# A change to a kernel

A Trainium2 kernel in raw Bass. Each change is traced through the code before it is run; then its result is given, and at the end why.

## The inputs

From the reference program:

~~~python
D_MODEL = 1024
BATCH = 1
SEQ = 256
DEPTH = 1
N_META = 16
RET_HEADS = 8
RET_QK_DIM = 128
RET_V_DIM = 128
RET_CHUNK = 128
ROPE_BASE = 10000.0
LRU_WIDTH = D_MODEL
LRU_BLOCKS = 4
LRU_BLOCK = LRU_WIDTH // LRU_BLOCKS
CONV_WIDTH = 4
LRU_C = 8.0
FFN_HIDDEN = ((8 * D_MODEL // 3 + 255) // 256) * 256
RET_QK = RET_HEADS * RET_QK_DIM
RET_V = RET_HEADS * RET_V_DIM
IN_COLS = 2 * RET_QK + 2 * RET_V + 2 * LRU_WIDTH + 2 * D_MODEL
NORM_EPS = 1e-6
CHUNK = 64
D_MIX = D_MODEL
D_MLSTM = D_MIX // 2
N_MLSTM_HEADS = 4
DH_MLSTM = D_MLSTM // N_MLSTM_HEADS
CONV_W = 4
D_GMLP = D_MIX - D_MLSTM
N_GMLP_GROUPS = 8
DG_GMLP = D_GMLP // N_GMLP_GROUPS
GMLP_BLOCK = 128
D_IN = 4 * D_MLSTM + 2 * N_MLSTM_HEADS + 2 * D_GMLP
N_EXPERT_GROUPS = 4
EXPERTS_PER_GROUP = 8
N_EXPERTS = N_EXPERT_GROUPS * EXPERTS_PER_GROUP
TOP_K = 2
D_FF_EXPERT = 512
MOE_BLOCK = 128
EPS = 1e-6
_drawn_inputs = setup_inputs
def setup_inputs(seed=0):
    out = dict(first_inputs(seed))
    for name, value in second_inputs(seed + 1).items():
        if name != "x":
            out[name + "_2"] = value
    return out
def setup_inputs(seed=0):
    import zlib
    import numpy as np
    out = dict(_drawn_inputs(seed))
    spreads = {}
    factors = {'lru_ba': 64.0,
     'lru_bx': 44.841,
     'b_igate_2': 64.0,
     'g_mlstm_out_2': 12.014,
     'g_gmlp_v_2': 49.28,
     'b_spatial_2': 64.0,
     'g_gmlp_out_2': 11.611,
     'b_router_group_2': 48.812,
     'b_router_expert_2': 24.703,
     'final_g_2': 8.382,
     'ffn_norm_w': 2.741,
     'norm2_g_2': 7.123}
    for name, (base, spread) in spreads.items():
        noise = np.random.default_rng([zlib.crc32(name.encode()), seed]).standard_normal(out[name].shape)
        drawn = base * np.exp(spread * noise) if base else spread * noise
        out[name] = __import__('jax').numpy.asarray(drawn.astype(out[name].dtype))
    for name, factor in factors.items():
        out[name] = (out[name] * factor).astype(out[name].dtype)
    return out
~~~

## The kernel

This version passes the check below. Parts that the changes do not touch are left out, as marked.

~~~python
from contextlib import ExitStack
import numpy as np
import concourse.bass as bass
from concourse import mybir
F32 = mybir.dt.float32
F32R = mybir.dt.float32r
ALU = mybir.AluOpType
ACT = mybir.ActivationFunctionType
AX = mybir.AxisListType
P = 128
D = 1024
KT = D // P
T = 256
NM = 16
# ... lines 15 to 21 left out
NS = 3
CAP = 64
NFIX = 4
PAIRS = (20, 16)
RSZ = 2200
NREG = 10
# ... lines 28 to 30 left out
ROWS2 = [("b_spatial_2", 8), ("g_mlstm_out_2", 4), ("g_gmlp_out_2", 4), ("final_norm_w", 8)]
def tables():
# ... lines 33 to 55 left out
    own = (np.arange(NE) < NFIX).astype(f)
    pl[:, 256:288] = own
    pl[:, 288:320] = own * CAP * np.arange(NE)
    pl[:, 320:352] = CAP * NFIX - CAP * own
# ... lines 60 to 62 left out
    above[:NFIX, 0] = BIG
    pl[:, 896:1024] = above.reshape(1, 128)
    blocks = np.tile(np.arange(40, dtype=f) - NFIX, (1, 1))
# ... lines 66 to 69 left out
class Tally:
    def __init__(self, sem):
        self.sem, self.n = sem, 0
# ... lines 73 to 121 left out
def build(nc, io, out):
    with ExitStack() as ctx:
        def sb(name, shape, dt=F32):
            return ctx.enter_context(nc.sbuf_tensor(name, shape, dt))
        def sem(name):
            return ctx.enter_context(nc.semaphore(name))
        ring = sb("ring", [P, NS, 4096])
        R = sb("R", [P, NREG, RSZ])
        xm = R[0:NM, 3, 0:1024]
        RB = sb("RB", [P, TT])
        par = sb("par", [P, 168])
        ident = sb("ident", [P, P])
        desc = R[:, 0, 2048:2112]
        wif = R[:, 0, 2112:2176].rearrange("p (k n) -> p k n", k=KT)
        wr = sb("wr", [P, KT, 36])
        rb = sb("rb", [P, 36])
        bif = sb("bif", [4, 2])
        sml = R[:, 5, 2048:2176]
        psum = [ctx.enter_context(nc.psum_tensor(f"pb{i}", [P, 512], F32)) for i in range(8)]
        with ExitStack() as cut:
            def sbr(name, shape):
                return cut.enter_context(nc.sbuf_tensor(name, shape, F32R))
            wh, wl = sbr("wh", [P, NW, 1024]), sbr("wl", [P, NW, 1024])
            ah, al = sbr("ah", [P, KT, TT]), sbr("al", [P, KT, TT])
            bh, bl = sbr("bh", [P, KT, T]), sbr("bl", [P, KT, T])
# ... lines 147 to 153 stand in the diff
        c1 = sb("c1", [P, 16])
        eid = sb("eid", [1, 40], mybir.dt.int32)
        live = sb("live", [1, 40], mybir.dt.int32)
        flag = sb("flag", [P, 1], mybir.dt.int32)
        def reg(i, cols=None, n=None):
            v = R[:, i, :]
            return v[:, 0:cols].rearrange("p (a b) -> p a b", a=n) if n else v
        def flat(v):
            return v.rearrange("p a b -> p (a b)")
        X = reg(0, 2048, 2)
        XC = X.rearrange("p t (h c) -> p t h c", h=2)
        prow = [R[:, 9, 0:128], R[:, 9, 128:256], R[:, 9, 256:384]]
        w_lru = R[:, 6:8, :].rearrange("p a b -> p (a b)")[:, 0:4096].rearrange("p (a g k n) -> p a g k n", a=2, g=4, k=2)
        XS = reg(2, 2048, 2)
        xsm = R[0:NM, 5, 0:1024]
        square = flat(st[:, 2:4, :])
        lruT = R[:, 4, 0:8 * 275].rearrange("p (a b) -> p a b", a=8)
        rotC, rotS = st[:, 0, 0:TT], st[:, 1, 0:TT]
        vm = st[0:NM, 2:4, :].rearrange("p a b -> p (a b)")
        cT, rT, iT = reg(3, 8 * TT, 8), reg(8, 8 * TT, 8), reg(9, 8 * TT, 8)
        aT, tT = reg(4, 8 * TT, 8), reg(2, 8 * TT, 8)
        dec = reg(7)[:, 0:H1 * TT].rearrange("p (a b) -> p a b", a=H1)
        kT, qT, V = reg(1, 8 * TT, 8), reg(6, 2048, 8), reg(5, 2048, 2)
        O, GR, GA, GB = reg(4, 2048, 2), reg(8, 2048, 2), reg(5, 2048, 2), reg(2, 2048, 2)
        LG = reg(3, 2048, 8)
        ssq = sml[:, 48:64].rearrange("p (t h) -> p t h", t=2)
        zf = iT[:, :, NM:TT]
# ... lines 181 to 187 stand in the diff
        VE = R[:, 6, 0:2 * 4 * 132].rearrange("p (t h d) -> p t h d", t=2, h=4)
        SO, UG = reg(7, 1024, 2), R[:, 7, 1024:2048].rearrange("p (a b) -> p a b", a=2)
        VG = reg(1, 1024, 2)
        gif = sml[:, 112:128].rearrange("p (t c) -> p t c", t=2)
        acol = sml[:, 64:80].rearrange("p (t x h) -> p t x h", t=2, x=2)
        WS = R[:, 3, 0:1024].rearrange("p (g t) -> p g t", g=8)
        Y = reg(2, 2048, 2)
        yss, vss, gss = sml[:, 80:88], sml[:, 88:90], sml[:, 90:106]
        tab, c40 = R[:, 6, 1024:2048], R[0:1, 6, 2048:2088]
        xT = R[:, 3, 0:2048].rearrange("p (k t) -> p k t", k=8)
        XH = flat(al)[:, 0:2048].rearrange("p (a k q) -> p a k q", a=2, k=KT)
        XL = flat(bh).rearrange("p (a k q) -> p a k q", a=2, k=KT)
        X8 = X.rearrange("p a (q k) -> p a k q", k=KT)
        U, ONE, OWN, OWN64, START, ONE32, IOTA, ABOVE = (tab[:, a:b] for a, b in (
            (0, 128), (128, 256), (256, 288), (288, 320), (320, 352), (352, 384), (384, 896), (896, 1024)))
        def rows(j):
            v = R[0:4, 9, 1024:2048] if j < 4 else R[0:4, 6, 1056:2080]
            return v.rearrange("p (j t) -> p j t", j=4)[:, j % 4, :]
        def gates2(i):
            return tmpb[:, i - 1, :]
# ... lines 208 to 210 left out
        for page, names in enumerate((ROWS0, ROWS1, ROWS2)):
            PAGE.append(sum(n for _, _, _, n in cuts))
            at = 0
            for name, n in names:
                col[name] = PAGE[page] + at
                cuts.append((name, page, at, n))
                at += n
        assert PAGE == [0, 8, P]
        n_page2 = at
        first_cut, cuts = cuts[0], cuts[1:]
        def pc(name, i=0):
            return par[:, col[name] + i:col[name] + i + 1]
        col["both_norms"] = P + n_page2
        g2rows = par[:, P + n_page2 + KT:P + n_page2 + 2 * KT]
        def par_rows(name):
            axes = ("a", "a b", "a b c")[len(io[name].shape) - 1]
# ... lines 227 to 234 stand in the diff
        s_sq, s_nv, s_np, s_xs, s_nt, s_nh, s_nl = (sem(n) for n in (
            "squares", "mean", "rstd", "x_scaled", "x_turned", "x_hi", "x_lo"))
        s_hi, s_lo, s_mm = sem("w_hi"), sem("w_lo"), sem("w_products")
        s_ea, s_ev = sem("out_by_act"), sem("out_by_dve")
        s_conv, s_gm, s_gate = (sem(n) for n in ("conv", "gate_products", "gates"))
        s_rbc, s_rbt, s_rb = (sem(n) for n in ("scales_wide", "scales_turned", "scales_rows"))
        s_sa, s_sc, s_sqr = sem("scan_act"), sem("scan_dve"), sem("scan_sqrt")
        s_qk = sem("qkT")
        s_hs, s_hd, s_ho, s_hc = (sem(n) for n in ("head_scores", "head_decayed", "head_out", "head_copied"))
        s_zg, s_zm, s_zh, s_zl = (sem(n) for n in ("z_gelu", "z_product", "z_hi", "z_lo"))
        s_on, s_op, s_og = sem("o_mean"), sem("o_rstd"), sem("o_gated")
        s_gt, s_gh, s_gl = sem("go_turned"), sem("go_hi"), sem("go_lo")
        s_m, s_mt, s_mh, s_ml = sem("mixed"), sem("mixed_turned"), sem("mixed_hi"), sem("mixed_lo")
        s_ft, s_fh, s_fl, s_h2 = (sem(n) for n in ("hidden_turned", "hidden_hi", "hidden_lo", "residual"))
        s_f1, s_f1a, s_f1p = sem("final_dve"), sem("final_squares"), sem("final_rstd")
        s_dn, s_xh, s_xl = sem("down_half"), sem("x_normed_hi"), sem("x_normed_lo")
        s_w8h, s_w8l, s_gif, s_gia = sem("if_hi"), sem("if_lo"), sem("if_products"), sem("if_copied")
        s_qt, s_qc, s_cq, s_cs = sem("qk_turned"), sem("qk_copied"), sem("qk_conv"), sem("qk_silu")
        s_ra, s_rd, s_rc, s_rr = sem("rows_act"), sem("rows_dve"), sem("rows_turned"), sem("rows_columns")
        s_wt, s_ws = sem("ws_turned"), sem("ws_masked")
        s_ms, s_md, s_me, s_mo, s_my = (sem(n) for n in ("m_scores", "m_weights", "m_exp", "m_out", "m_scaled"))
        s_vs, s_vn, s_vp, s_sp, s_gy = (sem(n) for n in ("vg_squares", "vg_dve", "vg_rstd", "spatial", "gated"))
        s_y, s_yp, s_yt, s_yh, s_yl = (sem(n) for n in ("y_dve", "y_rstd", "y_turned", "y_hi", "y_lo"))
        s_one = sem("ones")
        s_lg, s_rt_d, s_rt_a, s_rk = sem("logits"), sem("route_dve"), sem("route_act"), sem("ranks")
        s_sel, s_gx, s_xga, s_xgd = sem("selected"), sem("gathered"), sem("gather_act"), sem("gather_dve")
        s_ch, s_sg, s_hp, s_htp, s_ht = (sem(n) for n in ("chunk_used", "silu", "hidden", "hid_turned", "hidT"))
        s_ypa, s_ypd, s_cb, s_sw, s_swp, s_swt = (sem(n) for n in (
            "down_act", "down_dve", "combined", "sel_weights", "sel_turned", "swT"))
        s_pg, s_rx, s_rw, s_cf = (sem(n) for n in ("weight_positions", "route_exp_in", "route_weights", "route_flag"))
        s_eid, s_ln, s_lp, s_la = sem("block_experts"), sem("last_dve"), sem("last_rstd"), sem("last_squares")
# ... lines 266 to 295 left out
            for i, b, x in zip(tiles, banks or tiles, by):
                if x in "AD":
                    n_out[x] += 1
                    OUT[name, i] = ((s_ea if x == "A" else s_ev), n_out[x])
                if banks:
                    PRIOR[name, i] = OUT.get(user.get(b))
                    user[b] = (name, i)
        def pieces_of(name):
            return PIECES[NAMES.index(name)]
# ... lines 305 to 318 stand in the diff
        def halves(p, NQ):
            return p in (0, NQ - 1)
        def chunk_view(m):
            return slot_view(chunk_slot(m)).rearrange("p j (k n) -> p j k n", k=4 if m % 6 < 4 else 2)
        def chunk_row(m, kk):
            v = slot_view(chunk_slot(m))
            if m % 6 < 4:
                return v[:, kk // 4, kk % 4 * 512:kk % 4 * 512 + 512]
            return v[:, kk // 2, kk % 2 * 1024:kk % 2 * 1024 + 1024]
        def chunk_here(m, NQ):
            s = chunk_slot(m)
            dense = len([i for i in range(1, N0) if i % NS == s]) if s < NS else 0
            loads = sum(2 if halves(x // 6, NQ) else 1 for x in range(m + 1) if chunk_slot(x) == s)
            return s_ring[s], 16 * dense + 16 * loads
        def chunk_source(m):
            p, x = divmod(m, 6)
            if x < 4:
                return io[("w_gate_2", "w_up_2")[x % 2]][0], p, 8, 4 * (x // 2), 4
            return io["w_down_2"][0], p, 4, 2 * (x - 4), 2
        def whole_source(m):
            x = m % 6
            return io[("w_gate_2", "w_up_2", "w_down_2")[x // 2]][0], x % 2
# ... lines 341 to 350 stand in the diff
        def ring_piece(c):
            i, k, kn, _ = pieces[c]
            if NAMES[i] in COLUMNS:
                return ring_view(i)[:, :, k * P:(k + 1) * P]
            return ring_view(i)[:, k:k + kn, :]
        def cut_view(t, c):
            _, _, kn, n = pieces[c]
            return t[:, c % NW, 0:kn * n].rearrange("p (k n) -> p k n", k=kn)
        def sync(e):
# ... lines 360 to 368 left out
            for name, page, at, n in cuts[1::2]:
                e.dma_start(prow[page][at:at + n, :], par_rows(name)).then_inc(s_par, 16)
            for i, (w, k0, kn, c0, n) in enumerate(chunks):
                if i == 0:
                    continue
                if i >= NS:
                    e.wait_ge(s_lo, PIECES[i - NS][-1] + 1)
                src = w[k0 * P:(k0 + kn) * P, c0:c0 + n].rearrange("(k p) n -> p k n", p=P)
                e.dma_start(ring_view(i), src).then_inc(s_ring[i % NS], 16)
            def fixed(m, NQ):
                if not halves(m // 6, NQ):
                    w, j = whole_source(m)
                    e.dma_start(whole_run(m), whole_rows(w[m // 6 * 2 + j], m, 8 if m % 6 < 4 else 4)).then_inc(
                        s_ring[chunk_slot(m)], 16)
                    return
                w, p, per, k0, kn = chunk_source(m)
                for j in range(2):
                    v = w[2 * p + j].rearrange("(p k) n -> p k n", k=per)[:, k0:k0 + kn, :]
                    e.dma_start(chunk_view(m)[:, j], v).then_inc(s_ring[chunk_slot(m)], 16)
            e.wait_ge(s_lo, PIECES[N0 - 3][-1] + 1)
            fixed(0, PAIRS[0])
            e.wait_ge(s_y, N_YN)
            fixed(1, PAIRS[0])
            fixed(2, PAIRS[0])
            e.wait_ge(s_lo, PIECES[N0 - 2][-1] + 1)
            fixed(3, PAIRS[0])
            e.wait_ge(s_lo, PIECES[N0 - 1][-1] + 1)
            fixed(4, PAIRS[0])
# ... lines 397 to 413 stand in the diff
                    if halves(p, NQ):
                        for j in range(2):
                            v = w[bass.ds(which[j], 1)].rearrange("a (p k) n -> p (a k) n", k=per)[:, k0:k0 + kn, :]
                            e.dma_start(chunk_view(m)[:, j], v, cond=used[j] == 1, cond_hint=True).then_inc(
                                s_ring[chunk_slot(m)], 16)
                        continue
                    w, j = whole_source(m)
# ... lines 421 to 426 stand in the diff
                e.wait_ge(s_out, 32)
            e.wait_ge(s_cf, 2)
            over = e.value_load(flag[0:1, 0:1], min_val=0, max_val=1)
            with e.If(over == 1):
                experts(PAIRS[0])
            with e.Else():
                experts(PAIRS[1])
        def gpsimd(e):
            def power(v, m=P):
# ... lines 436 to 445 left out
            for dst, src in (
# ... lines 447 to 450 left out
                    (rb[:, 0:4], io["b_router_group_2"].partition_broadcast(P)[:, 0, :]),
                    (rb[:, 4:36], io["b_router_expert_2"].partition_broadcast(P)[:, 0, :]),
                    (bif[:, 0:1], io["b_igate_2"].rearrange("a h -> h a")),
                    (bif[:, 1:2], io["b_fgate_2"].rearrange("a h -> h a")),
                    (g2rows, io["norm2_g_2"].rearrange("a (p k) -> p (a k)", k=KT))):
                e.dma_start(dst, src).then_inc(s_c, 16)
            e.wait_ge(s_gm, 16)
            e.dma_start(reg(7)[:, 0:H1 * TT], io["dec"]).then_inc(s_dec, 16)
            e.wait_ge(s_on, 1)
            power(sml[:, 48:64]).then_inc(s_op, 1)
            e.wait_ge(s_nv, 4)
            power(sml[:, 1:3]).then_inc(s_np, 1)
# ... lines 463 to 470 stand in the diff
            e.wait_ge(s_f1, 6)
            power(sml[:, 1:3]).then_inc(s_f1p, 1)
            e.wait_ge(s_vn, 1)
            power(vss).then_inc(s_vp, 1)
            e.wait_ge(s_y, 3)
            power(gss).then_inc(s_yp, 1)
            e.wait_ge(s_y, 9)
            power(yss).then_inc(s_yp, 1)
            e.wait_ge(s_y, N_YN)
            e.dma_start(tab, io["place"]).then_inc(s_c3, 16)
            e.dma_start(c40, io["blocks"]).then_inc(s_c3, 16)
# ... lines 482 to 493 left out
        def tensor(e):
# ... lines 495 to 519 left out
            def columns(name, q, x):
                c, b = pieces_of(name)[q], PROJ[NAMES.index(name)][2][q]
                a, at = (0, 0) if name[0] == "k" or name[:3] == "lru" else (NM, 256 * (q % 2) if name[0] == "q" else 0)
                h, l = cut_view(wh, c), cut_view(wl, c)
                o = psum[b][:, at:at + TT - a]
# ... lines 525 to 536 left out
            def norm_turn():
                for k in range(KT):
# ... lines 539 to 544 left out
                    at = 0
                    for i in range(3):
                        m = SPAN[i][1]
                        src = (xm if i == 0 else X[:, i - 1, :])[:, k * P:(k + 1) * P]
                        t = turn(psum[3 + k % 5][:, at:at + m], src, m)
                        at += m
# ... lines 551 to 584 left out
            def values(h):
# ... lines 586 to 592 left out
                e.matmul(psum[b][:, 0:P], tmpb[:, s, 0:128], V[:, 0, hv], start=False, stop=True)
                e.matmul(psum[b][:, P:2 * P], st[0:NM, s, P:2 * P], vm[:, hv], start=True, stop=False)
                e.matmul(psum[b][:, P:2 * P], tmpb[:, s, 128:256], V[:, 0, hv], start=False, stop=False)
                e.matmul(psum[b][:, P:2 * P], tmpb[:, s, 256:384], V[:, 1, hv], start=False, stop=True).then_inc(s_ho, 1)
            e.wait_ge(s_nl, 8)
            for q in range(4):
# ... lines 599 to 603 left out
                if q == 2:
                    e.wait_ge(s_rbc, 3)
                    for i in range(3):
                        a, m = SPAN[i]
                        t = turn(psum[6][:, a:a + m], tmpb[0:m, 0, i * P:(i + 1) * P], m)
# ... lines 609 to 685 left out
            def x_turn(name, j0, banks):
                for i in (1, 2):
                    e.wait_ge(*OUT[name, i])
                turn4(banks[0], X, j0).then_inc(s_nt, 2)
                turn4(banks[1], X, j0 + 2).then_inc(s_nt, 2)
# ... lines 691 to 748 left out
            turn4(2, X, 0).then_inc(s_nt, 2)
            turn4(6, X, 2).then_inc(s_nt, 2)
            e.wait_ge(s_h2, 4)
            turn4(5, X, 4).then_inc(s_nt, 2)
            turn4(7, X, 6).then_inc(s_nt, 2)
# ... lines 754 to 768 left out
                if g == 3:
                    e.wait_ge(s_qc, 1)
                turn4((5, 6, 7, 5)[g], QK, 2 * g).then_inc(s_qt, 1)
            def gate_rows():
                e.wait_ge(s_gia, 1)
                for x in range(2):
                    for i in range(2):
                        t = turn(psum[2][0:4, x * 256 + i * P:x * 256 + (i + 1) * P], gif[:, i, 4 * x:4 * x + 4], P)
                t.then_inc(s_rc, 1)
# ... lines 778 to 784 stand in the diff
                t.then_inc(s_rc, 1)
            def ws_turn(half):
                e.wait_ge(s_spa, 16)
                if half == 0:
                    e.wait_ge(s_qc, 4)
                b = 6 + half
                for g in range(4):
                    t = turn(psum[b][:, g * P:(g + 1) * P], wsp[:, 4 * half + g, :], P)
                t.then_inc(s_wt, 1)
# ... lines 794 to 803 left out
            def m_values(h):
                s, b = h % 2, 6 + h % 2
                w = tmpb[:, s, :]
# ... lines 807 to 885 left out
            t.then_inc(s_lg, 1)
            CH = st[:, 0, :].rearrange("p (a i n) -> p a i n", a=8, i=2)[:, 6]
            e.wait_ge(s_rt_d, N_CH)
            e.wait_ge(s_c3, 32)
            e.matmul(psum[1][:, 32:96].rearrange("p (a n) -> p a n", a=2), ONE,
                     CH[:, 0:1, :].broadcast_to([P, 2, 32]), start=True, stop=False)
# ... lines 892 to 894 left out
            def experts(NQ):
                SEL, SELT, WCOL, XG, YH, YL, SW, HP, HT = expert_tiles()
                NG = NQ // 2
# ... lines 898 to 915 left out
                def weights_turn(g):
                    e.wait_ge(s_sw, 4 * g + 4)
                    e.wait_ge(s_hp, 2 * g + 1)
                    for c in range(2):
                        for i in range(2):
                            t = turn(psum[1][:, (2 * c + i) * P:(2 * c + i + 1) * P], SW[:, i, c * P:(c + 1) * P], P)
                    t.then_inc(s_swp, 1)
                def products(m, b):
# ... lines 924 to 926 left out
                    e.wait_ge(*chunk_here(m, NQ))
# ... lines 928 to 933 left out
                    t.then_inc(s_ch, 1)
                def whole(p, x, b):
                    g, off = p // 2, (p % 2) * P
                    for j in range(2):
                        e.wait_ge(*chunk_here(6 * p + 2 * x + j, NQ))
# ... lines 939 to 943 left out
                    t.then_inc(s_ch, 2)
                def whole_down(p, more):
                    e.wait_ge(s_ht, p + 1)
                    for j in range(2):
                        e.wait_ge(*chunk_here(6 * p + 4 + j, NQ))
                    for n in range(2):
# ... lines 950 to 953 left out
                        for kk in range(4):
                            for j in range(2):
                                t = e.matmul(psum[3 - n][64 * j:64 * j + 64, :], HT[:, kk, 64 * j:64 * j + 64],
                                             chunk_row(6 * p + 4 + j, kk)[:, 512 * n:512 * n + 512], start=kk == 0,
                                             stop=kk == 3)
                    t.then_inc(s_ch, 2)
                def hidden_turn(p):
                    e.wait_ge(s_hp, p + 1)
# ... lines 962 to 965 left out
                    for k in range(4):
                        t = turn(psum[3][:, k * P:(k + 1) * P], HP[:, k::4], P)
# ... lines 968 to 976 left out
                def last_down(p):
                    e.wait_ge(s_ht, p + 1)
                    e.wait_ge(s_ypd, 2 * p)
                    for n in range(2):
                        for c in range(2):
                            w = chunk_view(6 * p + 4 + c)
                            if n == 0:
                                e.wait_ge(*chunk_here(6 * p + 4 + c, NQ))
                            for k in range(2):
                                kk = 2 * c + k
                                for j in range(2):
                                    t = e.matmul(psum[3 - n][64 * j:64 * j + 64, :], HT[:, kk, 64 * j:64 * j + 64],
                                                 w[:, j, k, 512 * n:512 * n + 512], start=kk == 0, stop=kk == 3)
                        t.then_inc(s_ch, 1)
# ... lines 991 to 997 left out
                def down(p, more):
                    e.wait_ge(s_ht, p + 1)
                    for c in range(2):
                        m = 6 * p + 4 + c
                        w = chunk_view(m)
                        e.wait_ge(*chunk_here(m, NQ))
                        for n in range(2):
# ... lines 1005 to 1009 left out
                            for k in range(2):
                                kk = 2 * c + k
                                for j in range(2):
                                    t = e.matmul(psum[3 - n][64 * j:64 * j + 64, :], HT[:, kk, 64 * j:64 * j + 64],
                                                 w[:, j, k, 512 * n:512 * n + 512], start=kk == 0, stop=kk == 3)
                        t.then_inc(s_ch, 1)
                e.wait_ge(s_rt_d, N_POS)
                e.wait_ge(s_xl, 2)
                for p in range(NQ):
                    g = p // 2 + 1
                    more = g < NG
                    if p:
                        e.wait_ge(s_hp, p)
                    if not halves(p, NQ):
# ... lines 1024 to 1027 left out
                    for h in range(2) if halves(p, NQ) else ():
# ... lines 1029 to 1047 left out
                        down(p, more)
                    elif p < NQ - 1:
                        whole_down(p, more)
                    else:
                        last_down(p)
            e.wait_ge(s_cf, 2)
            over = e.value_load(flag[0:1, 0:1], min_val=0, max_val=1)
            with e.If(over == 1):
                experts(PAIRS[0])
# ... lines 1057 to 1066 stand in the diff
            def total(src, dst, m=P, w=D):
                return e.activation(square[0:m, 0:w], src, ACT.Square, accum_out=dst)
            state = [0]
            def hi():
                c = state[0]
                if c == len(pieces):
                    return
                state[0] += 1
                i, k, kn, n = pieces[c]
# ... lines 1076 to 1095 left out
            for name, page, at, n in cuts[0::2]:
                e.dma_start(prow[page][at:at + n, :], par_rows(name)).then_inc(s_par, 16)
# ... lines 1098 to 1105 left out
            for i in range(3):
# ... lines 1107 to 1112 left out
                total(xm if i == 0 else X[:, i - 1, :], sml[0:m, i:i + 1], m).then_inc(s_sq, 1)
# ... lines 1114 to 1192 left out
            gate_out("gr0", GR, 0, ACT.Silu, True)
# ... lines 1194 to 1197 left out
            gate_out("gr1", GR, 1, ACT.Silu, True)
# ... lines 1199 to 1254 left out
            for i in (1, 2):
                e.wait_ge(*OUT["wo1", i])
                e.wait_ge(s_sq, 2 + i)
                total(X[:, i - 1, :], sml[:, i:i + 1]).then_inc(s_sq, 1)
# ... lines 1259 to 1264 left out
            for j in range(7):
                n = 512 if j < 5 else 256
                if j < 6:
# ... lines 1268 to 1276 left out
                    for i in (1, 2):
# ... lines 1278 to 1280 left out
                        e.activation(gates2(i)[:, 0:n], psum[i - 1][:, 0:n], ACT.Silu, scale=sml[:, i:i + 1]).then_inc(s_ea, 1)
# ... lines 1282 to 1291 left out
            for i in range(2):
# ... lines 1293 to 1296 left out
                total(X[:, i, :], sml[:, 108 + i:109 + i]).then_inc(s_f1a, 1)
# ... lines 1298 to 1333 left out
            e.activation(flat(cqT), flat(cqT), ACT.Silu).then_inc(s_cs, 1)
# ... lines 1335 to 1339 left out
            def m_exp(h):
                e.wait_ge(s_md, 2 * h + 1)
                e.activation(tmpb[:, h % 2, 0:384], tmpb[:, h % 2, 0:384], ACT.Exp).then_inc(s_me, 1)
# ... lines 1343 to 1371 left out
            for i in (1, 2):
                e.wait_ge(*OUT["o21", i])
                e.wait_ge(*((s_sq, 6) if i == 2 else (s_vs, 2)))
                total(X[:, i - 1, :], sml[:, i:i + 1]).then_inc(s_sq, 1)
# ... lines 1376 to 1378 left out
            M = st[:, 0, :].rearrange("p (a i n) -> p a i n", a=8, i=2)
# ... lines 1380 to 1383 left out
            def experts(NQ):
                SEL, SELT, WCOL, XG, YH, YL, SW, HP, HT = expert_tiles()
                NG = NQ // 2
                def gather_out(g, kk):
                    e.wait_ge(s_gx, 4 * g + kk + 1)
                    if g >= 2:
                        e.wait_ge(s_ch, 12 * g - 14)
                    for k in (2 * kk, 2 * kk + 1):
                        t = e.activation(XG[g % 2][:, k, :], psum[2][:, (k % 2) * 256:(k % 2 + 1) * 256], Copy,
                                         scale=g2rows[:, k:k + 1])
                    t.then_inc(s_xga, 1)
                for p in range(NQ):
                    g = p // 2 + 1
                    more = g < NG
                    if p == 0:
                        gather_out(0, 0)
                        gather_out(0, 2)
# ... lines 1401 to 1407 stand in the diff
                    if p:
                        e.wait_ge(s_cb, 2 * p)
                    for n in range(2):
                        e.wait_ge(s_ch, 6 * p + 5 + n if p == NQ - 1 else 6 * p + 6)
                        e.activation(YH[:, n * 512:(n + 1) * 512], psum[3 - n][:, :], Copy,
                                     scale=WCOL[:, p % 2:p % 2 + 1]).then_inc(s_ypa, 1)
                for i in range(2):
                    e.wait_ge(s_ln, 3 + i)
                    if i:
                        e.wait_ge(s_la, 1)
                    total(X[:, i, :], sml[:, 110 + i:111 + i]).then_inc(s_la, 1)
            e.wait_ge(s_cf, 2)
            over = e.value_load(flag[0:1, 0:1], min_val=0, max_val=1)
            with e.If(over == 1):
                experts(PAIRS[0])
            with e.Else():
                experts(PAIRS[1])
        def vector(e):
# ... lines 1426 to 1465 left out
            def parameters():
# ... lines 1467 to 1469 left out
                e.tensor_tensor(par[:, P + n_page2:P + n_page2 + 8], par[:, col["final_norm_w"]:col["final_norm_w"] + 8],
# ... lines 1471 to 1485 left out
            def scales_wide():
                e.wait_ge(s_np, 3)
                for i in range(3):
                    m = SPAN[i][1]
                    e.tensor_copy(tmpb[0:m, 0, i * P:(i + 1) * P], sml[0:m, i:i + 1].broadcast_to([m, P])).then_inc(s_rbc, 1)
# ... lines 1491 to 1527 left out
            def rotate(name, q):
                h = 4 * int(name[1]) + q
                b = PROJ[NAMES.index(name)][2][q]
                if name[0] == "q":
                    n, o = 2, qT[:, h - 1:h + 1, :]
                    x, w = (v.rearrange("p (h t) -> p h t", h=2) for v in (psum[b][:, :], tmpb[:, h // 2 % 2, :]))
                    c, s = (v[:, NM:TT].unsqueeze(1).broadcast_to([P, 2, T]) for v in (rotC, rotS))
                else:
                    o, x, w, c, s = kT[:, h, :], psum[b][:, 0:TT], tmpb[:, h % 2, 0:TT], rotC, rotS
# ... lines 1537 to 1545 left out
            def decay(h):
# ... lines 1547 to 1553 left out
                e.tensor_tensor(tmpb[:, s, 0:256], psum[2][:, 256:512], dec[:, h, 0:256], mult)
                e.wait_ge(s_hs, 2 * h + 2)
                e.tensor_tensor(tmpb[:, s, 256:384], psum[5][:, 0:128], dec[:, h, 0:128], mult).then_inc(s_hd, 1)
# ... lines 1557 to 1645 left out
            def o_norm(i):
# ... lines 1647 to 1653 left out
                e.tensor_tensor(o3, o3, ssq[:, i, :].unsqueeze(2).broadcast_to([P, 8, P]), mult).then_inc(s_og, 1)
# ... lines 1655 to 1700 left out
            def residual(name, c):
                for i in (1, 2):
                    v = X[:, i - 1, c * 512:(c + 1) * 512]
# ... lines 1704 to 1726 left out
            def hidden_lo(j):
                nk = (512 if j < 5 else 256) // P
                for i in (1, 2):
                    at = (slice(None), slice(4 * (j % 2), 4 * (j % 2) + nk), slice((i - 1) * P, i * P))
                    e.wait_ge(s_fh, 2 * j + i)
                    e.tensor_tensor(al[at], psum[1 + i][:, 0:nk * P].rearrange("p (a c) -> p a c", a=nk), ah[at],
# ... lines 1733 to 1760 left out
            for c in range(2):
                e.wait_ge(*((s_mm, ACC["dn5"]) if c else (s_dn, 1)))
                for i in range(2):
                    v = X[:, i, c * 512:(c + 1) * 512]
                    e.tensor_tensor(v, v, psum[4 + 2 * i + c][:, :], add).then_inc(s_h2, 1)
            x_lo(2, 0, 2, "both_norms")
            x_lo(2, 2, 6, "both_norms")
            lo()
            x_lo(2, 4, 5, "both_norms")
            lo()
            x_lo(2, 6, 7, "both_norms")
            e.wait_ge(s_w8h, 1)
            e.tensor_tensor(wl8[:, :, :], wif, wh8[:, :, :], sub).then_inc(s_w8l, 1)
# ... lines 1774 to 1780 stand in the diff
                    e.wait_ge(s_f1a, 2)
                    mean(s1, D).then_inc(s_f1, 1)
                if q == 2:
                    e.wait_ge(s_f1p, 1)
                    e.wait_ge(s_f1a, 4)
                    e.tensor_tensor(ss, ss, s1, mult).then_inc(s_f1, 1)
                    e.wait_ge(s_f1, 4)
                    e.tensor_tensor(ss, ss, s1, mult).then_inc(s_f1, 1)
                    e.wait_ge(s_f1, 5)
                    mean(ss, D).then_inc(s_f1, 1)
                    for i in range(2):
                        e.tensor_scalar(X[:, i, :], XS[:, i, :], s1[:, i:i + 1], None, mult).then_inc(s_f1, 1)
# ... lines 1793 to 1842 left out
            def ws_mask(half):
                e.wait_ge(s_wt, half + 1)
                e.tensor_tensor(WS[:, 4 * half:4 * half + 4, :], psum[6 + half][:, :].rearrange("p (g t) -> p g t", g=4),
                                tri.rearrange("p (a t) -> p a t", a=1).broadcast_to([P, 4, P]), mult).then_inc(s_ws, 1)
# ... lines 1847 to 1863 left out
            for i in range(2):
                e.scalar_tensor_tensor(VG[:, i, :], VG[:, i, :], vss[:, i:i + 1], gv, mult, mult).then_inc(s_vn, 1)
            def m_weights(h):
                s = h % 2
                w = tmpb[:, s, :]
# ... lines 1869 to 1901 left out
            def squares(half, sums, n, at):
                v = Y[:, :, 512 * half:512 * half + 512]
                e.tensor_tensor(sq, v, v, mult).then_inc(s_y, 1)
                e.wait_ge(s_y, at + 1)
                e.tensor_reduce(sums, sq.rearrange("p a (g c) -> p (a g) c", g=512 // n), AX.X, add).then_inc(s_y, 1)
                e.wait_ge(s_y, at + 2)
                mean(sums, n).then_inc(s_y, 1)
            def normed(half, sums, n):
                g_ = 512 // n
                for i in range(2):
                    v = Y[:, i, 512 * half:512 * half + 512].rearrange("p (g c) -> p g c", g=g_)
                    e.tensor_tensor(v, v, sums[:, g_ * i:g_ * i + g_].unsqueeze(2).broadcast_to([P, g_, n]),
# ... lines 1914 to 1967 left out
            M = st[:, 0, :].rearrange("p (a i n) -> p a i n", a=8, i=2)
# ... lines 1969 to 1974 left out
            def wide(c, n):
                return c1[:, c:c + 2].unsqueeze(2).broadcast_to([P, 2, n])
            e.wait_ge(s_c, 144)
            e.wait_ge(s_lg, 1)
# ... lines 1979 to 1983 left out
            dg4 = desc[:, 32:36].rearrange("p (a n) -> p a n", a=1).broadcast_to([P, 2, 4])
            d32 = desc[:, 0:32].rearrange("p (a n) -> p a n", a=1).broadcast_to([P, 2, 32])
            e.memset(st[:, 1, 256:257], 0.0)
            step(e.tensor_reduce(both(0), Lg, AX.X, ALU.max))
# ... lines 1988 to 1990 left out
            step(e.tensor_reduce(both(2), G, AX.X, ALU.max))
# ... lines 1992 to 1996 left out
            e.tensor_tensor(x4(A)[:, 0], x4(Le)[:, 0], B4[:, 0, :].unsqueeze(2).broadcast_to([P, 4, 8]), add)
            step(e.tensor_tensor(x4(A)[:, 1], x4(Le)[:, 1], B4[:, 1, :].unsqueeze(2).broadcast_to([P, 4, 8]), add))
            def first_max(oh, c):
                step(e.tensor_reduce(both(c), A, AX.X, ALU.max))
                step(e.tensor_tensor(oh, A, wide(c, 32), ALU.is_equal))
                step(e.tensor_tensor(oh, oh, d32, mult))
                step(e.tensor_reduce(both(c + 2), oh, AX.X, ALU.max))
# ... lines 2004 to 2010 left out
            CE, CI, BH, DD = M[:, 0, 0, :], M[:, 0, 1, :], M[:, 1, 0, :], M[:, 1, 1, :]
# ... lines 2012 to 2014 left out
            def row(v):
                return v.rearrange("p (a n) -> p a n", a=1).broadcast_to([P, 2, 32])
# ... lines 2017 to 2020 left out
            step(e.tensor_tensor(CMP, tot.unsqueeze(2).broadcast_to([P, 32, 4]), ABOVE.rearrange("p (e c) -> p e c", e=32),
                                 ALU.is_gt))
            step(e.tensor_reduce(CE, CMP, AX.X, add))
            step(e.tensor_tensor_scan(EX[:, 1:32], ONE32[:, 0:31], CE[:, 0:31], 0.0, mult, add))
            e.tensor_tensor_scan(CI, ONE32, CE, 0.0, mult, add).then_inc(s_cf, 1)
            step(e.scalar_tensor_tensor(BH, EX, float(CAP), START, mult, add))
            e.wait_ge(s_cf, 1)
            e.tensor_scalar(flag[:, :], CI[:, 31:32], float(2 * PAIRS[1] - NFIX), None, ALU.is_gt).then_inc(s_cf, 1)
# ... lines 2029 to 2034 left out
            step(e.tensor_tensor(OH, OH, PV.unsqueeze(1).broadcast_to([P, 2, 2, 32]), mult))
            step(e.tensor_reduce(c1[:, 0:4].rearrange("p (a i) -> p a i", a=2), OH, AX.X, add))
            assert route.n == N_POS
            SEL, SELT, WCOL, XG, YH, YL, SW, HP, HT = expert_tiles()
            S2 = R[:, 6, 0:256]
# ... lines 2040 to 2052 left out
            def select_weights(g):
# ... lines 2054 to 2058 left out
                for i in range(2):
                    w = SW[:, i, :]
# ... lines 2061 to 2063 left out
                    e.tensor_scalar(S2, iota, q[:, 2 + i:3 + i], c1[:, 14 + i:15 + i], ALU.is_equal, mult).then_inc(s_sw, 1)
                    e.wait_ge(s_sw, 4 * g + 2 * i + 1)
                    e.tensor_tensor(w, w, S2, add).then_inc(s_sw, 1)
            def gather_out(g, kk):
                b = 3 if g == 0 else 2
                e.wait_ge(s_gx, 4 * g + kk + 1)
                if g >= 2:
                    e.wait_ge(s_ch, 12 * g - 14)
                for k in (2 * kk, 2 * kk + 1):
                    t = e.tensor_scalar(XG[g % 2][:, k, :], psum[b][:, (k % 2) * 256:(k % 2 + 1) * 256], g2rows[:, k:k + 1],
# ... lines 2074 to 2088 stand in the diff
            e.wait_ge(s_rt_a, 1)
            e.tensor_reduce(both(4), E4, AX.X, add).then_inc(s_rw, 1)
            e.wait_ge(s_rt_a, 2)
            e.tensor_scalar(both(12), both(14), 1.0, None, add).then_inc(s_rw, 1)
            e.wait_ge(s_rw, 2)
            e.reciprocal(both(4), both(4)).then_inc(s_rw, 1)
            e.reciprocal(both(12), both(12)).then_inc(s_rw, 1)
            e.wait_ge(s_rw, 4)
            e.tensor_tensor(both(12), both(12), both(4), mult).then_inc(s_rw, 1)
# ... lines 2098 to 2104 left out
            def experts(NQ):
                NG = NQ // 2
                def weights_out(g):
# ... lines 2108 to 2110 left out
                    e.tensor_reduce(WCOL, psum[1][:, :].rearrange("p (c t) -> p c t", c=2), AX.X, ALU.max)
                    e.tensor_scalar(SELT, psum[1][:, :].rearrange("p (c t) -> p c t", c=2), 0.0, None,
                                    ALU.is_gt).then_inc(s_swt, 1)
                for p in range(NQ):
                    g = p // 2 + 1
                    more = g < NG
                    if p % 2:
                        if more:
                            select_weights(g)
                        if g + 1 < NG:
                            select(g + 1)
                    e.wait_ge(s_ch, 6 * p + 4)
# ... lines 2123 to 2129 stand in the diff
                    e.tensor_copy(HT, psum[3][:, :].rearrange("p (k n) -> p k n", k=4)).then_inc(s_ht, 1)
                    if more:
                        gather_out(g, 2 * (p % 2) + 1)
                    if p == 0:
                        block_experts()
                    if p % 2 == 0:
                        weights_out(p // 2)
                    for n in range(2):
                        e.wait_ge(s_ypa, 2 * p + n + 1)
                        e.scalar_tensor_tensor(YL[:, n * 512:(n + 1) * 512], psum[3 - n][:, :], WCOL[:, p % 2:p % 2 + 1],
                                               YH[:, n * 512:(n + 1) * 512], mult, sub).then_inc(s_ypd, 1)
                for n in range(2):
                    e.wait_ge(s_cb, 2 * NQ - 1 + n)
                    for i in range(2):
                        v = X[:, i, n * 512:(n + 1) * 512]
                        e.tensor_tensor(v, v, psum[4 + 2 * i + n][:, :], add).then_inc(s_ln, 1)
# ... lines 2146 to 2151 stand in the diff
            over = e.value_load(flag[0:1, 0:1], min_val=0, max_val=1)
            with e.If(over == 1):
                experts(PAIRS[0])
            with e.Else():
                experts(PAIRS[1])
        block = ctx.enter_context(nc.Block())
        block.sync(sync)
        block.gpsimd(gpsimd)
        block.scalar(scalar)
        block.vector(vector)
        block.tensor(tensor)
_INS = ["x", "meta_tokens", "mix_norm_w", "w_in", "conv_w", "conv_b", "lru_wa", "lru_ba", "lru_wx", "lru_bx",
        "lru_lambda", "w_branch_ret", "w_branch_lru", "w_out", "ffn_norm_w", "w_ffn_in", "w_ffn_out",
        "final_norm_w", "norm1_g_2", "w_in_2", "conv_qk_2", "b_igate_2", "b_fgate_2", "g_mlstm_out_2", "g_gmlp_v_2",
        "w_spatial_2", "b_spatial_2", "g_gmlp_out_2", "w_out_2", "norm2_g_2", "w_router_group_2",
        "b_router_group_2", "w_router_expert_2", "b_router_expert_2", "w_gate_2", "w_up_2", "w_down_2", "final_g_2"]
# ... lines 2168 to 2171 left out
    arrays, io = {}, {}
# ... lines 2173 to 2182 left out
~~~

## The check

Each version is built for the chip and then run in the instruction-level simulator with its race detector on. The run must end, and the outputs must be finite and agree with the reference within bounds. A version can fail by a data race, a semaphore race, a deadlock, NaN or inf, wrong values, a read of memory that it has not written, or a refusal by the build. The simulator fills memory that was never written with NaN and refuses most reads of bytes that still belong to an earlier tile.

## Change 1, to the kernel above

~~~diff
--- before.py
+++ after.py
@@ -147,7 +147,7 @@
             st = cut.enter_context(nc.sbuf_tensor("st", [P, 4, 512], F32))
         ext, stay = sb("ext", [P, 8192]), sb("stay", [P, 6400])
         selt, sel2 = sb("selt", [P, 2, T], F32R), sb("sel2", [P, 2, 2, T], F32R)
-        fill = sb("fill", [P, 512])
+        silu = sb("silu", [P, 512])
         tmpb = sb("tmpb", [P, 2, 512])
         wh8, wl8 = sb("wh8", [P, KT, 8], F32R), sb("wl8", [P, KT, 8], F32R)
         den = sb("den", [P, 8])
@@ -181,7 +181,7 @@
         spl, nspl, tmp8, ttt = sml[:, 16:24], sml[:, 24:32], sml[:, 32:40], sml[:, 40:48]
         neg, tri = R[:, 8, 0:256], R[:, 8, 256:384]
         sel = R[0:4, 8, 384:896].rearrange("p (h m) -> p h m", h=4)
-        gv, fg, fnw = R[:, 8, 896:1408], R[:, 9, 0:1024], R[:, 3, 0:1024]
+        gv, fg, fnw = R[:, 8, 896:1408], R[:, 2, 0:1024], R[:, 3, 0:1024]
         wsp = R[:, 1, 1024:2048].rearrange("p (g s) -> p g s", g=8)
         sq = reg(1)[:, 1024:2048].rearrange("p (a b) -> p a b", a=2)
         QK, qkT, cqT = reg(3, 2048, 2), R[:, 4, 0:8 * 259].rearrange("p (a b) -> p a b", a=8), reg(5, 2048, 8)
@@ -227,8 +227,8 @@
             src = io[name].rearrange(f"{axes} -> ({axes})")
             return src.rearrange("(r p) -> r p", p=P)
         s_desc, s_x, s_par, s_lru, s_c, s_dec = (sem(n) for n in ("d_desc", "d_x", "d_par", "d_lru", "d_c", "d_dec"))
-        s_spa, s_c2, s_c3, s_out = (sem(n) for n in ("d_spa", "d_c2", "d_c3", "d_out"))
-        s_ring = [sem(f"d_ring{i}") for i in range(NS + 4)]
+        s_spa, s_c2, s_c3, s_out, s_fg = (sem(n) for n in ("d_spa", "d_c2", "d_c3", "d_out", "d_final_g"))
+        s_ring = [sem(f"d_ring{i}") for i in range(NS + 5)]
         s_xc, s_first, s_mix = [sem("d_x_left"), sem("d_x_right")], [sem(f"d_first{i}") for i in range(4)], sem("d_mix")
         s_rots = sem("rot_scaled")
         s_part, s_parT, s_lpad, s_spl, s_spa_ = (sem(n) for n in ("par_turned", "par_columns", "lru_pad", "splus", "splus_act"))
@@ -305,14 +305,16 @@
         def ring_turn(i):
             return s_ring[i % NS], 16 * (i // NS + (1 if i % NS else 0))
         ra_, rb_, rc_ = ((N0 + i) % NS for i in range(NS))
-        slots = [ra_, NS + 3, NS + 2, rb_, rc_, NS, NS + 1]
+        slots = [ra_, NS + 3, NS + 2, rb_, rc_, NS, NS + 1, NS + 4]
         def chunk_slot(m):
-            return slots[m % 7]
+            return slots[m % 8]
         def slot_view(s):
             if s < NS:
                 return ring[:, s, :].rearrange("p (j n) -> p j n", j=2)
             if s == NS + 2:
                 return R[:, 1:5:3, 0:2048]
+            if s == NS + 4:
+                return R[:, 3:10:6, 0:2048]
             if s == NS + 3:
                 return R[:, 7:9, :].rearrange("p a b -> p (a b)")[:, 0:4096].rearrange("p (j n) -> p j n", j=2)
             return ext[:, (s - NS) * 4096:(s - NS + 1) * 4096].rearrange("p (j n) -> p j n", j=2)
@@ -341,10 +343,10 @@
         def whole_run(m):
             s = chunk_slot(m)
             v = slot_view(s)
-            return v if s == NS + 2 else v.rearrange("p j n -> p (j n)")
+            return v if s in (NS + 2, NS + 4) else v.rearrange("p j n -> p (j n)")
         def whole_rows(w, m, per):
             v = w.rearrange("(p k) n -> p (k n)", k=per)
-            return v.rearrange("p (j n) -> p j n", j=2) if chunk_slot(m) == NS + 2 else v
+            return v.rearrange("p (j n) -> p j n", j=2) if chunk_slot(m) in (NS + 2, NS + 4) else v
         def ring_view(i):
             _, _, kn, _, n = chunks[i]
             return ring[:, i % NS, 0:kn * n].rearrange("p (k n) -> p k n", k=kn)
@@ -397,17 +399,19 @@
             e.wait_ge(s_mm, ACC["o21"])
             fixed(5, PAIRS[0])
             fixed(6, PAIRS[0])
+            e.wait_ge(s_lg, 1)
+            fixed(7, PAIRS[0])
             def experts(NQ):
                 which, used = [None, None], [None, None]
-                for m in range(7, 6 * NQ):
-                    e.wait_ge(s_ch, m - 6)
+                for m in range(8, 6 * NQ):
+                    e.wait_ge(s_ch, m - 7)
                     w, p, per, k0, kn = chunk_source(m)
                     if 2 * p < NFIX:
                         fixed(m, NQ)
                         continue
                     if m % 6 == 0:
                         if p == NFIX // 2:
-                            e.wait_ge(s_eid, 4)
+                            e.wait_ge(s_eid, 8)
                         for j in range(2):
                             which[j] = e.value_load(eid[0:1, 2 * p + j:2 * p + j + 1], min_val=0, max_val=NE - 1)
                             used[j] = e.value_load(live[0:1, 2 * p + j:2 * p + j + 1], min_val=0, max_val=1)
@@ -421,6 +425,8 @@
                     v = w[bass.ds(which[j], 1)].rearrange("a r n -> (a r) n")
                     e.dma_start(whole_run(m), whole_rows(v, m, 8 if m % 6 < 4 else 4), cond=used[j] == 1,
                                 cond_hint=True).then_inc(s_ring[chunk_slot(m)], 16)
+                e.wait_ge(s_ch, 6 * (NQ - 2))
+                e.dma_start(fg, io["final_g_2"].rearrange("(a n) -> a n", a=1).partition_broadcast(P)[:, 0, :]).then_inc(s_fg, 16)
                 for i in range(2):
                     e.wait_ge(s_ln, 7 + i)
                     e.dma_start(out[0, i * P:(i + 1) * P, :], X[:, i, :]).then_inc(s_out, 16)
@@ -463,8 +469,7 @@
             e.dma_start(wsp, io["w_spatial_2"][0].rearrange("g t s -> t g s")).then_inc(s_spa, 16)
             for dst, src in ((neg, io["neg"]), (tri, io["tri"]), (R[0:4, 8, 384:896], io["sel"][0:4, :]),
                              (gv, io["g_gmlp_v_2"].partition_broadcast(P)[:, 0, :]),
-                             (fnw, io["final_norm_w"].rearrange("(a n) -> a n", a=1).partition_broadcast(P)[:, 0, :]),
-                             (fg, io["final_g_2"].rearrange("(a n) -> a n", a=1).partition_broadcast(P)[:, 0, :])):
+                             (fnw, io["final_norm_w"].rearrange("(a n) -> a n", a=1).partition_broadcast(P)[:, 0, :])):
                 e.dma_start(dst, src).then_inc(s_c2, 16)
             e.wait_ge(s_f1, 3)
             power(sml[:, 108:110]).then_inc(s_f1p, 1)
@@ -778,7 +783,7 @@
             def rows_turned():
                 e.wait_ge(s_rd, 10)
                 e.wait_ge(s_ra, 3)
-                e.wait_ge(s_c2, 96)
+                e.wait_ge(s_c2, 80)
                 for i in range(2):
                     turn(psum[2][:, 8 * i:8 * i + 4], rows(5)[:, i * P:(i + 1) * P], 4)
                     t = turn(psum[2][:, 8 * i + 4:8 * i + 8], rows(0)[:, i * P:(i + 1) * P], 4)
@@ -1057,10 +1062,10 @@
             with e.Else():
                 experts(PAIRS[1])
         def expert_tiles():
-            SW, WCOL = R[:, 3, 1536:2048].rearrange("p (i n) -> p i n", i=2), sml[:, 16:18]
+            SW, WCOL = R[:, 6, 512:1024].rearrange("p (i n) -> p i n", i=2), sml[:, 16:18]
             XG = [R[:, a, 0:2048].rearrange("p (k n) -> p k n", k=8) for a in (2, 5)]
             YH, YL = flat(bl)[:, 0:1024], flat(bl)[:, 1024:2048]
-            HT = R[:, 3, 0:512].rearrange("p (k n) -> p k n", k=4)
+            HT = tmpb[:, 1, :].rearrange("p (k n) -> p k n", k=4)
             return sel2[:, :, :, :], selt[:, :, :], WCOL, XG, YH, YL, SW, tmpb[:, 0, :], HT
         def scalar(e):
             Copy = ACT.Copy
@@ -1401,7 +1406,7 @@
                     e.wait_ge(s_ch, 6 * p + (3 if halves(p, NQ) else 2))
                     if p:
                         e.wait_ge(s_hp, p)
-                    e.activation(R[:, 3, 512:1024], psum[0][:, :], ACT.Silu).then_inc(s_sg, 1)
+                    e.activation(silu[:, :], psum[0][:, :], ACT.Silu).then_inc(s_sg, 1)
                     if more:
                         gather_out(g, 2 * (p % 2))
                     e.wait_ge(s_swt, p // 2 + 1)
@@ -1774,7 +1779,7 @@
             s1, ss = sml[:, 108:110], sml[:, 1:3]
             def scales(q):
                 if q == 0:
-                    e.wait_ge(s_c2, 96)
+                    e.wait_ge(s_c2, 80)
                     for i in range(2):
                         e.wait_ge(s_h2, 3 + i)
                         e.tensor_tensor(XS[:, i, :], X[:, i, :], fnw, mult).then_inc(s_f1, 1)
@@ -2074,15 +2079,19 @@
                                         None, mult)
                 t.then_inc(s_xgd, 1)
             def block_experts():
-                n = 40 - NFIX
-                cmp = R[0:1, 9, 1024:1024 + 32 * n].rearrange("p (b e) -> p b e", b=n)
-                ef = R[0:1, 6, 2088:2088 + n]
-                e.tensor_tensor(cmp, c40[0:1, NFIX:40].unsqueeze(2).broadcast_to([1, n, 32]),
-                                CI[0:1, :].rearrange("p (a n) -> p a n", a=1).broadcast_to([1, n, 32]),
-                                ALU.is_ge).then_inc(s_eid, 1)
-                e.wait_ge(s_eid, 1)
-                e.tensor_reduce(ef, cmp, AX.X, add).then_inc(s_eid, 1)
-                e.wait_ge(s_eid, 2)
+                n = 12
+                cmp = R[0:1, 6, 1024:1024 + 32 * n].rearrange("p (b e) -> p b e", b=n)
+                ef = R[0:1, 6, 2088:2088 + 40 - NFIX]
+                for r in range(3):
+                    at = NFIX + n * r
+                    if r:
+                        e.wait_ge(s_eid, 2 * r)
+                    e.tensor_tensor(cmp, c40[0:1, at:at + n].unsqueeze(2).broadcast_to([1, n, 32]),
+                                    CI[0:1, :].rearrange("p (a n) -> p a n", a=1).broadcast_to([1, n, 32]),
+                                    ALU.is_ge).then_inc(s_eid, 1)
+                    e.wait_ge(s_eid, 2 * r + 1)
+                    e.tensor_reduce(ef[:, n * r:n * r + n], cmp, AX.X, add).then_inc(s_eid, 1)
+                e.wait_ge(s_eid, 6)
                 e.tensor_scalar(eid[:, NFIX:40], ef, float(NE - 1), None, ALU.min).then_inc(s_eid, 1)
                 e.tensor_scalar(live[:, NFIX:40], ef, float(NE - 1), None, ALU.is_le).then_inc(s_eid, 1)
             select(0)
@@ -2123,7 +2132,7 @@
                     e.wait_ge(s_sg, p + 1)
                     if p:
                         e.wait_ge(s_htp, p)
-                    e.tensor_tensor(HP, R[:, 3, 512:1024], psum[1][:, :], mult).then_inc(s_hp, 1)
+                    e.tensor_tensor(HP, silu[:, :], psum[1][:, :], mult).then_inc(s_hp, 1)
                     e.wait_ge(s_htp, p + 1)
                     if p:
                         e.wait_ge(s_ch, 6 * p)
@@ -2146,6 +2155,7 @@
                 for i in range(2):
                     e.wait_ge(s_la, i + 1)
                     mean(sml[:, 110 + i:111 + i], D).then_inc(s_ln, 1)
+                e.wait_ge(s_fg, 16)
                 for i in range(2):
                     e.wait_ge(s_lp, i + 1)
                     e.scalar_tensor_tensor(X[:, i, :], X[:, i, :], sml[:, 110 + i:111 + i], fg, mult, mult).then_inc(s_ln, 1)
~~~

### Trace

1. Hunks in order.
- `fill` becomes `silu`, same [P, 512].
- `fg` moves from R row 9 to R row 2, columns 0:1024.
- A semaphore `s_fg` and an eighth ring semaphore are added (`NS + 5`).
- `slots` has 8 entries; slot NS+4 is `R[:, 3:10:6, 0:2048]`.
- `whole_run` and `whole_rows` keep two runs for NS+4.
- Sync adds `fixed(7)` behind `s_lg`, starts its loop at 8 with `m - 7`, waits `s_eid` 8, and loads `fg`.
- Gpsimd drops the `fg` load; two `s_c2` waits go from 96 to 80.
- SW moves to row 6 (512:1024), HT to `tmpb[:, 1]`, the silu output to `silu`.
- `block_experts` works in three rounds with `cmp` in row 6. Vector waits `s_fg`.

2. Name `fill`. No printed line uses it, and space does not grow. Whether an omitted line uses it cannot be seen.

3. Slot geometry. `3:10:6` picks rows 3 and 9, both below NREG = 10. The view is [P, 2, 2048], the same shape as `R[:, 1:5:3, 0:2048]`. `chunk_view` splits 2048 as 4×512 or 2×1024, and `chunk_row` takes `kk // 4` or `kk // 2` as the run. Partitions stay in dim 0, and the later step of 6 rows of R stays within a partition inside the tensor. The source split of 4096 into 2×2048 matches.

4. Which chunk goes first into NS+4? m = 7: p = 1, x = 1, `halves(1, NQ)` false for 20 and 16, so it is one whole load of expert 3's gate, inc 16. `chunk_here(7)` gives slot NS+4, dense 0, loads 1, value 16. Next m = 15 (p = 2) gives 32. For NQ = 20 the last is m = 119, in halves, adding 32; for NQ = 16 it is m = 95, also 7 mod 8 and also in halves. The formula counts both. `s_ring` has indices 0 to NS+4, so the index is legal.

5. Reuse. Chunk m replaces m-8, which must be consumed. `e.wait_ge(s_ch, m - 7)`: m = 8 waits 1, chunk 0 done. m = 15 waits 8: p = 1's first pair (6, 7) increments by 2 to reach 8. m = 119 waits 112, chunk 111 = 6·18+3, the up pair. Increments by 2 come after both chunks are read. In `last_down`, n = 0's increment precedes the last read of its chunks, but only chunks of the last p are involved and nothing overwrites them. The increments sit on matmuls, and the Trainium skill's TensorE page states that matmuls complete in program order. This reuse holds.

6. Does `fixed(7)` overwrite row 3 too early? Row 3 holds xm, cT, LG, fnw, QK, WS and xT in turn. `rows` of xT feed the logits, and `e.wait_ge(s_lg, 1)` follows `t.then_inc(s_lg, 1)`. The XH and XL tiles live in `al` and `bh`, outside R. fnw is read in `scales(0)`, far earlier, whose results X depends on. The old expert tenants of row 3 were HT (0:512), silu output (512:1024) and SW (1536:2048); all three moved, and both engines' silu expressions were edited. Row 3 is free on printed lines.

7. Row 9. Earlier tenants: prow, iT, rows(0..3) at 1024:2048 and old fg at 0:1024. `rows(0)` is read by the PE in `rows_turned`, before `s_lg` on the same engine. The old `cmp` reached 1024+1152 = 2176 in row 9 and would have clashed; it moved. Route temporaries printed are in `st`, c1 and row 6. Definitions of A, Lg and CMP are omitted.

8. New `cmp`: row 6, columns 1024:1408 on partition 0. That covers U, ONE, OWN, OWN64, START and ONE32 (ends 384 after 1024, so exactly 1408). IOTA begins at 1408 and later `select_weights(g)` reads it: untouched. ABOVE is untouched too. U and ONE are PE operands of the rank products; the positions DVE computes come from them, before `assert route.n == N_POS`. START and ONE32 are DVE reads in route, earlier on the same in-order engine. No printed expert code reads ONE or U.

9. The rounds. at = 4, 16, 28, ending at 40; ef columns 0:12, 12:24, 24:36, located 2088:2124 < 2200, beside c40's 2048:2088. Semaphore: round 0 gives 1, wait 1, gives 2. Round 1 waits 2, gives 3, waits 3, gives 4. Round 2 waits 4, gives 5, waits 5, gives 6. Wait 6, then 7 and 8. Thus each read after write and each reuse of `cmp` has its wait. Sync waits 8 at m = 12 before reading eid and live. Could this lock? m = 12 is needed at p = 2; `block_experts` runs at p = 0 and needs only chunks up to 3, loaded beforehand. No cycle.

10. SW at row 6, 512:1024. S2 is 0:256, and tab starts at 1024; no printed overlap in this phase. VE (0:1056) is read by the mLSTM values before the output projection. Omitted lines 2040 to 2052 could hold other temporaries. SW's own write-and-turn waits are unchanged.

11. HT in `tmpb[:, 1, :]`, HP in `tmpb[:, 0, :]`: disjoint 512-column halves, both F32. Printed older users of half 1 are gates2(2), the heads, and `m_exp`, all ahead of X. HT's overwrite still follows `e.wait_ge(s_ch, 6 * p)`, so p-1's down products are over. `silu`: ACT writes after `s_hp >= p`, the previous multiply; DVE reads after `s_sg >= p + 1`. Closed by those waits.

12. fg in row 2. Row 2 is XG[0], used for even g. NG = 10 or 8, so the last g is 9 or 7, in row 5. The last even g is 8 (p = 16, 17) or 6 (p = 12, 13). Sync waits `6 * (NQ - 2)`: 108 or 84, i.e. all of p ≤ 17 or ≤ 13 done. Could a gather write row 2 later? That would be g = NG, excluded by `more = g < NG`. The loop's own last wait, 112 or 88, is already stronger. Y and XS in row 2 are older than XG. DVE waits `s_fg` 16, the whole count of its only DMA, before reading fg. Both branches issue that DMA before sync waits `s_ln` 7, so no cycle.

13. `s_c2`: the list now has neg, tri, sel, gv, fnw = 5 transfers, 80. Both printed waits say 80. Any omitted wait on 96 would hang, but none is visible.

14. Skipped conditional loads. An unused block reads the slot's old weights. NS+4 was wholly filled by chunk 7, both rows 0:2048, so the stale values are finite and meet a zero gather.

15. Weighing: no printed line gives a fault. The riskiest new access is the chunk 7 load into rows 3 and 9; `e.wait_ge(s_lg, 1)` closes it against xT, and the moves of HT, SW, silu, fg and `cmp` close the rest. The remaining doubt is omitted uses of `fill` and route temporaries. The forecast is a pass.

Verdict before the run: it passes the check (chance of passing: 82 in 100).

### Result

The version passed the check. It also gave the right result on a Trainium2 chip.

## Why change 1 passed

A near version failed with a data race:

~~~text
RaceCondition: Single-core race (core 0)
WRITE(R) without proper synchronization with prior op READ(R) which is DVE instruction #645, but this WRITE is only synchronized with DVE instructions through #644.
Prior Instruction I-5793 : DVE TensorReduce wait:S[block_experts]>=1 out=[dt.float32@R_set+15288:[[22000, 1], [1, 12]]] in=[dt.float32@R_set+14224:[[22000, 1], [32, 12], [1, 32]]] op=AluOpType.add axis=AxisListType.X  update:S[block_experts]++1
[cut]
~~~

From that version to this one:

~~~diff
--- before.py
+++ after.py
@@ -2085,4 +2085,6 @@
                 for r in range(3):
                     at = NFIX + n * r
+                    if r:
+                        e.wait_ge(s_eid, 2 * r)
                     e.tensor_tensor(cmp, c40[0:1, at:at + n].unsqueeze(2).broadcast_to([1, n, 32]),
                                     CI[0:1, :].rearrange("p (a n) -> p a n", a=1).broadcast_to([1, n, 32]),
~~~

The easiest place to break is `block_experts`. One `cmp` buffer, row 6 columns 1024:1408 on partition 0, now serves three rounds. Round r+1's `tensor_tensor` overwrites the bytes that round r's `tensor_reduce` reads. In the passing version `e.wait_ge(s_eid, 2 * r)` waits for that reduction's increment: 2 before round 1, 4 before round 2.

The near version lacks exactly this wait and its `if r:`. Its message names a DVE `TensorReduce`, I-5793, with `wait:S[block_experts]>=1`. It reads R at 14224 = 6·2200 + 1024, which is `cmp`, and writes 15288 = 6·2200 + 2088, which is `ef[:, 0:12]`, so it is round 0. The unsynchronised WRITE is not named; it is likely round 1's comparison into `cmp`. "only synchronized with DVE instructions through #644" fits: the wait for 1 covers the first comparison, but nothing covers the reduction, #645.

The deciding rule fits the message: a later DVE write over an earlier DVE read needs a semaphore wait or an explicit drain, and queue order does not count. The Trainium skill's VectorE page measures the same-engine read-after-write hazard on silicon, not this write-after-read. The near version on a chip: not run.

The trace in hindsight. The forecast was right. Step 9 decided it: values 1 to 6, with "each reuse of `cmp` has its wait". No step that the result turns on states a falsehood. The recount agrees: columns 1408 and 2124, waits 8, 112 and 88, `s_c2` 80.

Step 8's "earlier on the same in-order engine" is true but does not close the overwrite of START and ONE32, as the near run shows. For ONE32's last read, the CI scan, `e.wait_ge(s_cf, 1)` does; START's read sits in `step`, whose body is left out. Steps 2, 7, 10 and 13 left doubts on omitted lines, and step 14's "zero gather" rests on unprinted selection code. The pass settles `fill` and a stray wait on 96, and shows no race in the temporaries in the simulator.

To carry over. When one large scratch computation is split into rounds that reuse a smaller buffer, check for a wait on the last reader of the previous round before the next write, even when both run on the Vector engine.
